# A change to a kernel

A Trainium2 kernel in raw Bass. Each change is traced through the code before it is run; then its result is given, and at the end why.

## The inputs

From the reference program:

~~~python
D_MODEL = 1024
BATCH = 1
SEQ = 256
DEPTH = 2
N_MIXERS = 4
HEAD_DIM = 64
N_HEADS = D_MODEL // HEAD_DIM
ROPE_THETA = 10000.0
RMS_EPS = 1e-6
NEG_INF = -1e30
ATTN_QBLOCK = 128
MOBA_BLOCK = 256
MOBA_TOPK = 3
MOBA_QCHUNK = 32
MLA_HEADS = N_HEADS
MLA_Q_LORA = 3 * D_MODEL // 8
MLA_KV_LORA = D_MODEL // 4
MLA_NOPE = HEAD_DIM
MLA_ROPE = HEAD_DIM // 2
MLA_V = HEAD_DIM
DIL_GROUPS = ((128, 1), (512, 4), (2048, 16))
DIL_HEADS = N_HEADS
DIL_BLOCK = 128
SB_HEADS = N_HEADS
SB_QBLOCK = 128
D_FF = ((8 * D_MODEL // 3 + 255) // 256) * 256
CONV_WIDTH = 3
CHUNK = 64
N_MIXERS_2 = 2
POOL_WINDOWS = (2, 4, 8, 16)
POOL_GROUPS = len(POOL_WINDOWS)
POOL_GW = D_MODEL // POOL_GROUPS
N_HEADS_2 = 16
HEAD_DIM_2 = D_MODEL // N_HEADS_2
LEFT_CHUNKS = 8
BAND_CHUNKS = LEFT_CHUNKS + 1
BAND = BAND_CHUNKS * CHUNK
REL_CLIP = 256
D_FF_2 = 2816
CONV_W = 3
N_A = (DEPTH + 1) // 2
N_B = DEPTH // 2
EPS = 1e-6
_drawn_inputs = setup_inputs
def setup_inputs(seed=0):
    out = dict(first_inputs(seed))
    for name, value in second_inputs(seed + 1).items():
        if name != "x":
            out[name + "_2"] = value
    return out
def setup_inputs(seed=0):
    import zlib
    import numpy as np
    out = dict(_drawn_inputs(seed))
    spreads = {}
    factors = {'norm_mix': 4.531,
     'b_q_norm': 8.0,
     'b_kv_norm': 8.0,
     'ffn_conv_b': 3.134,
     'mix_norm_2': 3.622,
     'ffn_norm_2': 3.356,
     'pool_b_2': 2.757,
     'attn_q_norm_2': 8.0,
     'attn_k_norm_2': 8.0,
     'attn_rel_bias_2': 5.712,
     'ffn_conv_b_2': 4.837}
    for name, (base, spread) in spreads.items():
        noise = np.random.default_rng([zlib.crc32(name.encode()), seed]).standard_normal(out[name].shape)
        drawn = base * np.exp(spread * noise) if base else spread * noise
        out[name] = jnp.asarray(drawn.astype(out[name].dtype))
    for name, factor in factors.items():
        out[name] = (out[name] * factor).astype(out[name].dtype)
    return out
~~~

## The kernel

This version passes the check below. Parts that the changes do not touch are left out, as marked.

~~~python
from contextlib import ExitStack
import numpy as np
import concourse.bass as bass
from concourse import mybir
F32 = mybir.dt.float32
F32R = mybir.dt.float32r
I32 = mybir.dt.int32
ALU = mybir.AluOpType
ACT = mybir.ActivationFunctionType
AX_X = mybir.AxisListType.X
S, D, KD = 256, 1024, 8
NF = 22
NG = 4
UNIT = 2048
RAW, RING = 3, 5
LOOK = 2
EPS = 1e-6
MAGIC = 1597463007.0
VECS = [("norm_mix", 16), ("norm_ffn", 16), ("norm_final", 8), ("mix_norm_2", 16), ("ffn_norm_2", 16),
        ("pool_b", 8), ("pool_scale", 8), ("b_q_norm", 3), ("b_kv_norm", 2), ("q_norm", 1), ("k_norm", 1),
        ("conv_w", 4 * 3 * NF), ("conv_b", 4 * NF)]
VEC_AT, VEC_N = {}, 0
# ... lines 23 to 25 left out
CONSTS = [("ident", 128), ("cos0", 128), ("sin0", 128), ("cos1", 64), ("sin1", 64), ("mask0", 384),
          ("mask3", 384)]
CON_AT, CON_N = {}, 0
# ... lines 29 to 33 left out
    def qkv(name):
        unit = lambda part, g: plan.append((name, part * 4 + g, KD, 256))
        for g in range(4):
            for part in (1, 0, 2):
                unit(part, g)
    def out(name):
        for m in range(4):
            plan.append((name, m, KD, 256))
    def ffn(layer):
        for i in range(11):
            plan.append((f"gate{layer}", i, KD, 256))
            plan.append((f"up{layer}", i, KD, 256))
        for m in range(4):
            for c, nk in enumerate((8, 8, 6)):
                plan.append((f"down{layer}_{c}", m, nk, 256))
# ... lines 49 to 65 left out
class Engine:
    def __init__(self, name, sem):
        self.name, self.sem, self.n, self.queue, self.seen = name, sem, 0, [], {}
    def wait(self, *tokens):
        for t in tokens:
            if t is None:
                continue
            sem, value = t
            if self.seen.get(id(sem), 0) < value:
                self.seen[id(sem)] = value
                self.queue.append(lambda e, sem=sem, value=value: e.wait_ge(sem, value))
    def do(self, fn, *tokens):
        self.wait(*tokens)
        self.n += 1
        self.queue.append(lambda e: fn(e).then_inc(self.sem, 1))
        return (self.sem, self.n)
    def quiet(self, fn, *tokens):
        self.wait(*tokens)
        self.queue.append(fn)
    def now(self):
        return (self.sem, self.n)
    def play(self, e):
        for fn in self.queue:
            fn(e)
def build(nc, dram, out):
    plan = unit_plan()
    with ExitStack() as ctx:
        def sb(name, shape, dt=F32, stack=ctx):
            return stack.enter_context(nc.sbuf_tensor(name, shape, dt))
        def sem(name):
            return ctx.enter_context(nc.semaphore(name))
        PE = Engine("pe", sem("s_pe"))
        AC = Engine("act", sem("s_act"))
        DV = Engine("dve", sem("s_dve"))
        PO = Engine("pool", sem("s_pool"))
        SP = Engine("sp", sem("s_sp"))
# ... lines 102 to 156 left out
        bank = [ctx.enter_context(nc.psum_tensor(f"bank{i}", [128, 512], F32)) for i in range(4)]
        SB = ctx.enter_context(nc.psum_tensor("SB", [128, 2, 512], F32))
        TB = ctx.enter_context(nc.psum_tensor("TB", [128, 2, 512], F32))
        def cst(name):
            n = dict(CONSTS)[name]
            return con[:, CON_AT[name]:CON_AT[name] + n]
        def vcol(name, i):
            return vec[:, VEC_AT[name] + i:VEC_AT[name] + i + 1]
# ... lines 165 to 171 left out
        def load_unit():
            n = stream["dma"]
            if n >= len(plan):
                return
            name, i, nk, w = plan[n]
            SP.wait(lo_t.get(n - RAW))
            SP.quiet(lambda e: e.dma_start(raw[n % RAW][:, 0:nk * w], dram[name][i]).then_inc(s_raw[n % RAW], 16))
            stream["dma"] += 1
        def raw_here(n):
            return (s_raw[n % RAW], 16 * (n // RAW + 1))
        def split_hi():
            n = stream["hi"]
            if n >= len(plan) or (n >= RING and n - RING not in used):
                return False
            _, _, nk, w = plan[n]
            hi_t[n] = AC.do(lambda e: e.activation(whi[n % RING][:, 0:nk * w], raw[n % RAW][:, 0:nk * w], ACT.Copy),
                            raw_here(n), used.get(n - RING))
            stream["hi"] += 1
            return True
        def split_lo():
            n = stream["lo"]
            if n >= stream["hi"]:
                return
            _, _, nk, w = plan[n]
            lo_t[n] = DV.do(lambda e: e.tensor_tensor(wlo[n % RING][:, 0:nk * w], raw[n % RAW][:, 0:nk * w],
                                                      whi[n % RING][:, 0:nk * w].bitcast(F32), ALU.subtract),
                            hi_t[n], raw_here(n), used.get(n - RING))
            stream["lo"] += 1
            load_unit()
        def ahead(n):
            if lazy["on"]:
                ready(n)
                lazy["n"] = n
                return
            while stream["hi"] < n + LOOK + 2 and split_hi():
                if stream["hi"] > 1:
                    split_lo()
            while stream["lo"] < min(stream["hi"], n + LOOK + 1):
                split_lo()
        lazy = {"on": False, "n": 0}
        def catch_up():
            if stream["hi"] < lazy["n"] + LOOK + 2:
                split_hi()
            if stream["lo"] < min(stream["hi"], lazy["n"] + LOOK + 1):
                split_lo()
        def ready(n):
            while stream["lo"] <= n:
                if stream["hi"] <= stream["lo"]:
                    assert split_hi()
                split_lo()
        def unit(n):
            _, _, nk, w = plan[n]
            r = n % RING
            return (whi[r][:, 0:nk * w].rearrange("p (k n) -> p k n", k=nk),
                    wlo[r][:, 0:nk * w].rearrange("p (k n) -> p k n", k=nk))
        at = {"unit": 0}
        def next_unit():
            at["unit"] += 1
            return at["unit"] - 1
        free = [[] for _ in range(4)]
        turn = {"n": 0}
        held = set()
        def take():
            while True:
                b = turn["n"] % 4
                turn["n"] += 1
                if b not in held:
                    return b
        def hold():
            b = take()
            held.add(b)
            return b
        def three(po, ah, al, bh, bl, start, stop, tokens=(), done=False):
            PE.quiet(lambda e: e.matmul(po, ah, bh, start=start, stop=False, skip_group_check=True), *tokens)
            PE.quiet(lambda e: e.matmul(po, ah, bl, start=False, stop=False, skip_group_check=True))
            last = lambda e: e.matmul(po, al, bh, start=False, stop=stop, skip_group_check=True)
            if done:
                return PE.do(last)
            PE.quiet(last)
        def tensorT(n, b, k0, k1, ch_t, act_h, act_l, first, last, kk=0, mt=2):
            wh, wl = unit(n)
            po = bank[b][:, :].rearrange("p (m s) -> p m s", m=2)
            tok = None
            for k in range(k0, k1):
                for m in range(mt):
                    end = last and k == k1 - 1
                    waits = [hi_t[n], lo_t[n], *ch_t(k + kk)] + (free[b] if first and k == k0 and m == 0 else [])
                    tok = three(po[:, m, :], wh[:, k, m * 128:(m + 1) * 128], wl[:, k, m * 128:(m + 1) * 128],
                                act_h[:, k + kk, :], act_l[:, k + kk, :],
# ... lines 261 to 265 left out
        def split_x_hi(k, gain, gi):
            g = vcol(gain, gi) if isinstance(gain, str) else gain[:, gi:gi + 1]
            a = AC.do(lambda e: e.activation(xh[:, k, :], xT[:, k, :], ACT.Copy, scale=g), x_t[k], t_vec, PE.now())
            def low():
                d = DV.do(lambda e: e.scalar_tensor_tensor(out=xl[:, k, :], in0=xT[:, k, :], scalar=g,
                                                           in1=xh[:, k, :].bitcast(F32), op0=ALU.mult,
                                                           op1=ALU.subtract), a)
                xs_t[k] = [a, d]
            return low
        def split_x(k, gain, gi):
            split_x_hi(k, gain, gi)()
# ... lines 277 to 286 left out
            def add():
                ss_t["t"] = sq_free["t"] = DV.do(
                    lambda e: e.tensor_tensor(ssum[:, :, :], ssum[:, :, :], dst[:, :, :], ALU.add), a, ss_t["t"])
# ... lines 290 to 292 left out
        def scaled_squares(c):
            dst = ssum2 if c == 0 else sq2
            for m in range(2):
                a = AC.do(lambda e, m=m: e.activation(dst[:, m, :], xT[:, 2 * c + m, :], ACT.Square,
                                                      scale=vcol("norm_final", 2 * c + m)), x_t[2 * c + m],
                          ss2["sq"], t_vec)
            ss2["t"] = a if c == 0 else DV.do(lambda e: e.tensor_tensor(ssum2[:, :, :], ssum2[:, :, :], sq2[:, :, :],
                                                                        ALU.add), a, ss2["t"])
            ss2["sq"] = ss2["t"] if c else None
        def rsqrt(v, y, t, tok):
            tok = DV.do(lambda e: e.tensor_scalar(t.bitcast(I32), v.bitcast(I32), 1, None,
                                                  ALU.logical_shift_right), tok)
            tok = DV.do(lambda e: e.tensor_scalar(y.bitcast(I32), t.bitcast(I32), -1.0, MAGIC, ALU.mult,
                                                  ALU.add), tok)
            for _ in range(3):
                tok = DV.do(lambda e: e.scalar_tensor_tensor(out=t, in0=y, scalar=-0.5, in1=v, op0=ALU.mult,
                                                             op1=ALU.mult), tok)
                tok = DV.do(lambda e: e.tensor_tensor(t, t, y, ALU.mult), tok)
                tok = DV.do(lambda e: e.scalar_tensor_tensor(out=y, in0=t, scalar=1.5, in1=y, op0=ALU.add,
                                                             op1=ALU.mult), tok)
            return tok
# ... lines 314 to 316 left out
        def token_sums(src, dst, tok):
            for h in range(2):
                for c in range(2):
                    fn = lambda e, h=h, c=c: e.matmul(dst[:, h:h + 1], src[:, c, h * 128:(h + 1) * 128],
                                                      ones[:, 0:1], start=(h == 0 and c == 0), stop=(c == 1),
                                                      skip_group_check=True)
                    if h == 1 and c == 1:
                        return PE.do(fn)
                    PE.quiet(fn, tok, t_ones, *s_free["t"])
        def rms_col():
            m = token_sums(ssum, SB[:, 0, :], ss_t["t"])
            v = DV.do(lambda e: e.tensor_scalar(rv, SB[:, 0, 0:2], 1.0 / D, EPS, ALU.mult, ALU.add), m, AC.now(),
                      PE.now())
            s_free["t"] = [v]
            r_t["col"] = rsqrt(rv, rcol, rt, v)
        def rms_row(col=None, row=None, q=0):
            col = rcol if col is None else col
            row = rb if row is None else row
            for h in range(2):
                t = DV.do(lambda e, h=h: e.tensor_scalar(dg[:, h, :], ident, col[:, h:h + 1], None, ALU.mult),
                          r_t["col"], t_con, PE.now())
            PE.quiet(lambda e: e.matmul(TB[:, q, 0:128], ones[:, :], dg[:, 0, :], start=True, stop=True,
                                        skip_group_check=True), t, *tb_free["t"])
            m = PE.do(lambda e: e.matmul(TB[:, q, 128:256], ones[:, :], dg[:, 1, :], start=True, stop=True,
                                         skip_group_check=True))
            r_t["row"] = DV.do(lambda e: e.tensor_copy(row[:, :], TB[:, q, 0:256]), m)
            tb_free["t"] = [r_t["row"]]
        def residual(b, c, tok, gain=None, gi=0, sums=True):
            r = DV.do(lambda e: e.tensor_tensor(xT[:, 2 * c:2 * c + 2, :].rearrange("p k s -> p (k s)"),
                                                bank[b][:, :], xT[:, 2 * c:2 * c + 2, :].rearrange("p k s -> p (k s)"),
                                                ALU.add), tok, *xs_t[2 * c], *xs_t[2 * c + 1], AC.now())
            free[b] = [r]
            x_t[2 * c] = x_t[2 * c + 1] = r
            if sums:
# ... lines 351 to 356 left out
        def ffn(layer, func, next_gain, next_gi, sums=True):
# ... lines 358 to 365 left out
            def evacuate(i, bg, bu, tg, tu, top):
# ... lines 367 to 370 left out
                d0 = DV.do(lambda e: e.tensor_tensor(g[:, :, 2:S + 2], pg, rbb, ALU.mult), tg, r_t["row"], pads,
                           conv_read.get(i - 2))
                free[bg] = [d0]
                rest = late.pop(0)() if late else None
                a0 = AC.do(lambda e: e.activation(ct[:, 0, :], g[:, 0, 0:S], ACT.Identity, scale=cw(0, 2 * i),
                                                  bias=cb(2 * i)), d0)
                a1 = AC.do(lambda e: e.activation(ct[:, 1, :], g[:, 1, 0:S], ACT.Identity, scale=cw(0, 2 * i + 1),
                                                  bias=cb(2 * i + 1)), d0)
                if rest:
# ... lines 380 to 386 left out
                d1 = DV.do(lambda e: e.tensor_tensor(ub[:, :, :], pu, rbb, ALU.mult), tu)
                free[bu] = [d1]
                for tap in (1, 2):
                    for m, a in ((0, a0), (1, a1)):
# ... lines 391 to 402 left out
                def finish():
                    d3 = DV.do(lambda e: e.tensor_tensor(hb[:, :, :], ct[:, :, :], ub[:, :, :], ALU.mult), a2, d1,
                               hs_t[2 * i - 1][0])
                    tk = {}
                    def high():
                        tk["a"] = AC.do(lambda e: e.activation(hh[:, 2 * i:2 * i + 2, :], hb[:, :, :], ACT.Copy), d3)
                    def low():
                        d4 = DV.do(lambda e: e.tensor_tensor(hl[:, 2 * i:2 * i + 2, :], hb[:, :, :],
                                                             hh[:, 2 * i:2 * i + 2, :].bitcast(F32), ALU.subtract),
                                   tk["a"])
                        hs_t[2 * i] = hs_t[2 * i + 1] = [tk["a"], d4]
                    return high, low
# ... lines 415 to 450 left out
        def natural(n, banks, act_h, act_l, act_t, halves=None):
# ... lines 452 to 454 left out
            for h in (range(2) if halves is None else halves):
# ... lines 456 to 458 left out
                for k in range(nk):
                    waits = [hi_t[n], lo_t[n], *act_t(k)] + (free[b] if k == 0 and new else [])
                    sl = slice(h * 128, (h + 1) * 128)
                    tok = three(po, act_h[:, k, sl], act_l[:, k, sl], wh[:, k, :], wl[:, k, :],
# ... lines 463 to 465 left out
        def stat(i, j):
            return small[:, 3 + i, 4 * (j % 3):4 * (j % 3) + 4]
# ... lines 468 to 471 left out
        v_t = {}
        def scores(j, heads, scale, mask, m_t):
            sc, mxs, nms, lsum = scs[j % 3], stat(0, j), stat(1, j), stat(2, j)
            for a, (q, k, toks) in enumerate(heads):
                PE.quiet(lambda e, a=a, q=q, k=k: e.matmul(SB[:, a, 0:128], q[:, 0:128], k[:, 0:128], start=True,
                                                           stop=True, skip_group_check=True), *toks, *s_free["t"])
                m = PE.do(lambda e, a=a, q=q, k=k: e.matmul(SB[:, a, 128:384], q[:, 128:256], k[:, 0:256],
                                                            start=True, stop=True, skip_group_check=True))
            d = DV.do(lambda e: e.scalar_tensor_tensor(out=sc[:, :, :], in0=SB[:, :, 0:384], scalar=scale, in1=mask,
                                                       op0=ALU.mult, op1=ALU.add), m, *m_t, *sc_free[j % 3])
            s_free["t"] = [d]
            d1 = DV.do(lambda e: e.tensor_reduce(mxs[:, 0:2], sc[:, :, 0:128], AX_X, ALU.max), d)
            d2 = DV.do(lambda e: e.tensor_reduce(mxs[:, 2:4], sc[:, :, 128:384], AX_X, ALU.max), d)
            d3 = DV.do(lambda e: e.tensor_scalar(nms, mxs, -1.0, None, ALU.mult), d1, d2)
            for a in range(2):
                for h, sl in ((0, slice(0, 128)), (1, slice(128, 384))):
                    x = AC.do(lambda e, a=a, h=h, sl=sl: e.activation(
                        sc[:, a, sl], sc[:, a, sl], ACT.Exp, bias=nms[:, 2 * h + a:2 * h + a + 1],
                        accum_out=lsum[:, 2 * h + a:2 * h + a + 1]), d3)
            p_t[j] = x
        def normalize(j):
            sc, lsum, linv = scs[j % 3], stat(2, j), stat(3, j)
            d = DV.do(lambda e: e.reciprocal(linv, lsum), p_t[j])
            for a in range(2):
                for h, sl in ((0, slice(0, 128)), (1, slice(128, 384))):
                    x = DV.do(lambda e, a=a, h=h, sl=sl: e.tensor_scalar(
                        sc[:, a, sl], sc[:, a, sl], linv[:, 2 * h + a:2 * h + a + 1], None, ALU.mult), d)
            p_t[j] = x
        def transposes(j):
            sc = scs[j % 3]
            for a in range(2):
                for c in range(3):
                    m = PE.do(lambda e, a=a, c=c: e.transpose(TB[:, a, c * 128:(c + 1) * 128],
                                                              sc[:, a, c * 128:(c + 1) * 128], ident),
                              p_t[j], *tb_free["t"])
            sc_free[j % 3] = [m]
            x = AC.do(lambda e: e.activation(pt[:, :, :], TB[:, :, 0:384], ACT.Copy), m, *pt_free["t"])
            tb_free["t"] = [x]
            pt_t[j] = x
        def values(j):
            b = take()
            for a in range(2):
                o = slice(64 * a, 64 * a + 64)
                col = slice((2 * j + a) * 64, (2 * j + a) * 64 + 64)
                PE.quiet(lambda e, a=a, o=o, col=col: e.matmul(bank[b][o, 0:128], vv[:, 0, col], pt[:, a, 0:128],
                                                               start=True, stop=True, skip_group_check=True),
                         pt_t[j], *v_t[j // 2], *free[b])
                PE.quiet(lambda e, a=a, o=o, col=col: e.matmul(bank[b][o, 128:256], vv[:, 0, col], pt[:, a, 128:256],
                                                               start=True, stop=False, skip_group_check=True))
# ... lines 521 to 523 left out
            pt_free["t"] = [m]
            a_ = AC.do(lambda e: e.activation(oh[:, j, :], bank[b][:, 0:256], ACT.Copy), m)
            d_ = DV.do(lambda e: e.tensor_tensor(ol[:, j, :], bank[b][:, 0:256], oh[:, j, :].bitcast(F32),
                                                 ALU.subtract), a_)
            free[b] = [a_, d_]
            o_t[j] = [a_, d_]
        def project_out(gain, gi, sums=True):
            n0, n1_ = next_unit(), next_unit()
            bb = [None, None]
            st = {}
            ow = lambda k: o_t[k]
            def piece(ks):
                def run():
                    for k in ks:
                        if k == 0:
                            ahead(n0)
                            ahead(n1_)
                            st["b"] = (hold(), hold())
                        b0, b1 = st["b"]
                        st["t0"] = tensorT(n0, b0, k, k + 1, ow, oh, ol, k == 0, k == KD - 1)
                        st["t1"] = tensorT(n1_, b1, k, k + 1, ow, oh, ol, k == 0, k == KD - 1)
                return run
            def finish():
                used[n0] = used[n1_] = st["t1"]
                held.clear()
                ready(n0 + 5)
                for c in (2, 3):
                    n = next_unit()
                    b = take()
                    t = used[n] = tensorT(n, b, 0, KD, ow, oh, ol, True, True)
                    if c == 2:
                        residual(st["b"][0], 0, st["t1"], gain, gi, sums)
                        residual(st["b"][1], 1, st["t1"], gain, gi, sums)
                    residual(b, c, t, gain, gi, sums)
            return (lambda ks: piece(ks)()), finish
        def heads_mixer(kind, gain, gi):
            last = {}
            rc = {}
            def begin():
                rms_col()
                if kind == 0:
                    for h in range(2):
                        for nm, c in (("cos0", 0), ("sin0", 1)):
                            rc["t"] = DV.do(lambda e, h=h, nm=nm, c=c: e.tensor_scalar(
                                crs[:, c, h, :], cst(nm)[:, h * 64:(h + 1) * 64], rcol[:, h:h + 1], None, ALU.mult),
                                r_t["col"], t_con)
            def group(g):
                ns, st = {}, {}
                def half(part, h):
                    def run():
                        if h == 0:
                            ns[part] = next_unit()
                        n = ns[part]
                        if h == 0:
                            ahead(n)
                            st[part] = hold()
                        st[part, h] = natural(n, [st[part]], xh, xl, lambda k: xs_t[k], halves=[h])[0]
                        if h == 1:
                            used[n] = st[part, 1]
                            held.discard(st[part])
                            if g == 0 and part == 1:
                                begin()
                            evacuate(part)
                    return run
                def evacuate(part):
                    b, t = st[part], st[part, 1]
                    if part == 2:
                        for h in range(2):
                            a = AC.do(lambda e, h=h: e.activation(vv[:, h, g * 256:(g + 1) * 256],
                                                                  bank[b][:, h * 256:(h + 1) * 256], ACT.Copy,
                                                                  scale=rcol[:, h:h + 1]), t, r_t["col"])
                        free[b] = [a]
                        v_t[g] = [a]
                        return
                    dst = n1 if part == 0 else n2
                    flat = dst[:, :, 0:256]
                    if kind == 0:
                        tmp = rtmp
                        ps = bank[b][:, :].rearrange("p (t h d) -> p t h d", t=2, h=4)
                        fl = flat.rearrange("p t (h d) -> p t h d", h=4)
                        tm = tmp[:, :, 0:256].rearrange("p t (h d) -> p t h d", h=4)
                        wide = lambda c, lo, n: crs[:, c, :, lo:lo + n].unsqueeze(2).to_broadcast([128, 2, 4, n])
                        for q in range(2):
                            src = slice(32 - 32 * q, 64 - 32 * q)
                            d1 = DV.do(lambda e, q=q, src=src: e.tensor_tensor(
                                tm[:, :, :, 32 * q:32 * q + 32], ps[:, :, :, src], wide(1, 32 * q, 32), ALU.mult),
                                t, rc["t"], last.get("tmp"))
                        for h in range(2):
                            d0 = DV.do(lambda e, h=h: e.tensor_tensor(
                                fl[:, h], ps[:, h], crs[:, 0, h, :].unsqueeze(1).to_broadcast([128, 4, 64]),
                                ALU.mult), t, rc["t"], last.get(part))
                        free[b] = [d0, d1]
                        d = DV.do(lambda e: e.tensor_tensor(flat, flat, tmp[:, :, 0:256], ALU.add), d0, d1)
                        last["tmp"] = d
                        st["n", part] = d
                    else:
                        for h in range(2):
                            a = AC.do(lambda e, h=h: e.activation(flat[:, h, :], bank[b][:, h * 256:(h + 1) * 256],
                                                                  ACT.Copy, scale=rcol[:, h:h + 1]),
                                      t, r_t["col"], last.get(part))
                        free[b] = [a]
                        x = AC.do(lambda e: e.activation(rtmp[:, :, 0:256], flat, ACT.Square), a, last.get("tmp"))
                        ss = small[:, 7, 0:8]
                        vs = small[:, 8, 0:8]
                        ys = small[:, 9 + part, 0:8]
                        tt = small[:, 11, 0:8]
                        d = DV.do(lambda e: e.tensor_reduce(
                            ss.rearrange("p (t h) -> p t h", t=2),
                            rtmp[:, :, 0:256].rearrange("p t (h d) -> p t h d", h=4), AX_X, ALU.add), x)
                        last["tmp"] = d
                        d = DV.do(lambda e: e.tensor_scalar(vs, ss, 1.0 / 64, EPS, ALU.mult, ALU.add), d)
                        d = rsqrt(vs, ys, tt, d)
                        for h in range(2):
                            f4 = flat[:, h, :].rearrange("p (h d) -> p h d", h=4)
                            st["n", part] = DV.do(lambda e, h=h, f4=f4: e.tensor_tensor(
                                f4, f4, ys[:, 4 * h:4 * h + 4].unsqueeze(2).to_broadcast([128, 4, 64]), ALU.mult), d)
                def turn_over(part):
                    def run():
                        src = n1 if part == 0 else n2
                        dst = (qT if part == 0 else kT)[g % 2]
                        b = take()
                        for c in range(2):
                            for h in range(2):
                                m = PE.do(lambda e, c=c, h=h: e.transpose(
                                    bank[b][:, c * 256 + h * 128:c * 256 + (h + 1) * 128],
                                    src[:, h, c * 128:(c + 1) * 128], ident), st["n", part], t_con, *free[b])
                        last[part] = m
                        kw = {"scale": vcol("q_norm" if part == 0 else "k_norm", 0)} if kind == 3 else {}
                        a = AC.do(lambda e: e.activation(dst[:, :, :].rearrange("p c s -> p (c s)"), bank[b][:, :],
                                                         ACT.Copy, **kw), m, PE.now())
                        free[b] = [a]
                        tt_t[g, part] = a
                    return run
                def bias():
                    if kind == 3:
                        load = (s_bias[0], 16 * (g + 1))
                        SP.wait(bw_free["t"], bm_t.get(g - 1))
                        SP.quiet(lambda e: e.dma_start(bw[0][:, :, :], dram["bias"][g]).then_inc(s_bias[0], 16))
                        m3 = cst("mask3")
                        p0 = PO.do(lambda e: e.tensor_tensor(
                            bm[g % 2][:, :, 0:128], bw[0][:, :, 128:256],
                            m3[:, 0:128].unsqueeze(1).to_broadcast([128, 4, 128]), ALU.add),
                            load, t_con, sc_read[g - 2] if g >= 2 else None)
                        p1 = PO.do(lambda e: e.tensor_tensor(
                            bm[g % 2][:, :, 128:384], bw[0][:, :, :],
                            m3[:, 128:384].unsqueeze(1).to_broadcast([128, 4, 256]), ALU.add))
                        bm_t[g] = p1
                return half, turn_over, bias
            tt_t, bm_t, sc_read = {}, {}, {}
            bw_free = {"t": PE.now()}
            def pair_heads(j):
                g, c = j // 2, j % 2
                tk = [tt_t[g, 0], tt_t[g, 1]]
                return [(qT[g % 2][64 * a:64 * a + 64, c, :], kT[g % 2][64 * a:64 * a + 64, c, :], tk)
                        for a in range(2)]
            def mask_of(j):
                if kind == 0:
                    return cst("mask0").unsqueeze(1).to_broadcast([128, 2, 384]), [t_con]
                g, c = j // 2, j % 2
                return bm[g % 2][:, 2 * c:2 * c + 2, :], [bm_t[g]]
            groups = [group(g) for g in range(NG)]
            half, turn_over, bias = groups[0]
            bias()
            for p in (half(1, 0), half(1, 1), half(0, 0), half(0, 1), half(2, 0), turn_over(1), half(2, 1),
                      groups[1][0](1, 0)):
                p()
            def slots_of(g):
                turn_q = groups[g][1](0)
                if g == 3:
                    return [[turn_q], [groups[3][0](2, 1)], [], []]
                half, turn_over, bias = groups[g + 1]
                bias()
                after = groups[g + 2][0](1, 0) if g < 2 else half(2, 0)
                v = [half(2, 0)], [turn_over(1), half(2, 1)]
                if g == 2:
                    v = [], [turn_over(1)]
                return [[half(1, 1), turn_q], [half(0, 0)], [], [], [half(0, 1)], *v, [after]]
            sc_free[0] = sc_free[1] = sc_free[2] = [PE.now()]
            weave(slots_of, pair_heads, 0.125, mask_of, gain, gi, sc_read)
        def weave(slots_of, pair_heads, scale, mask_of, gain, gi, sc_read):
            def run(pieces):
                for p in pieces:
                    p()
            def step(j, slots):
                if j >= 1:
                    normalize(j - 1)
                run(slots[0])
                if j >= 2:
                    transposes(j - 2)
                scores(j, pair_heads(j), scale, *mask_of(j))
                run(slots[1])
                catch_up()
                if j >= 2:
                    values(j - 2)
                run(slots[2])
                catch_up()
                run(slots[3])
            lazy["on"], lazy["n"] = True, at["unit"] - 1
            for g in range(3):
                slots = slots_of(g)
                step(2 * g, slots[0:4])
                step(2 * g + 1, slots[4:])
                sc_read[g] = DV.now()
            slots = slots_of(3)
            step(6, slots)
            wo, finish = project_out(gain, gi)
            step(7, [[], [lambda: wo([0, 1])], [lambda: wo([2, 3])], [lambda: wo([4])]])
            normalize(7)
            transposes(6)
            wo([5])
            values(6)
            transposes(7)
            catch_up()
            wo([6])
            values(7)
            wo([7])
            lazy["on"] = False
            finish()
        def latent_mixer(gain, gi):
            tcol = small[:, 12, 0:4]
            c_t = {}
            banks_of = {}
            ns = [next_unit() for _ in range(3)]
            ahead(ns[0])
            for i, n in enumerate(ns):
                ahead(n)
                w = plan[n][3]
                b = take()
                t = used[n] = natural(n, [b], xh, xl, lambda k: xs_t[k])[-1]
                if i == 0:
                    rms_col()
                for h in range(2):
                    a = AC.do(lambda e, h=h, b=b, i=i, w=w: e.activation(
                        cc[:, h, i * 256:i * 256 + w], bank[b][:, h * 256:h * 256 + w], ACT.Copy,
                        scale=rcol[:, h:h + 1]), t, r_t["col"])
                free[b] = [a]
                c_t[i] = a
                if i:
                    latent_chunks(c_t[i - 1], (0, 1) if i == 1 else (2, 3))
            latent_chunks(c_t[2], (4,))
            lv, ly, lt = small[:, 13, 0:4], small[:, 14, 0:4], small[:, 15, 0:4]
            for h in range(2):
                AC.do(lambda e, h=h: e.activation(n1[:, 0, 0:384], cc[:, h, 0:384], ACT.Square,
                                                  accum_out=tcol[:, h:h + 1]), c_t[2], AC.now())
                a = AC.do(lambda e, h=h: e.activation(n1[:, 1, 0:256], cc[:, h, 384:640], ACT.Square,
                                                      accum_out=tcol[:, 2 + h:3 + h]), AC.now())
            d = DV.do(lambda e: e.tensor_scalar(lv[:, 0:2], tcol[:, 0:2], 1.0 / 384, EPS, ALU.mult, ALU.add), a)
            d = DV.do(lambda e: e.tensor_scalar(lv[:, 2:4], tcol[:, 2:4], 1.0 / 256, EPS, ALU.mult, ALU.add), a)
            l_t = rsqrt(lv, ly, lt, d)
            cs, sn = (cst(x).rearrange("p (t d) -> p t d", t=2) for x in ("cos1", "sin1"))
            krs = cc[:, :, 640:672]
            d = DV.do(lambda e: e.tensor_tensor(kr[:, :, :], krs, cs, ALU.mult), c_t[2], t_con)
            tmp = rtmp[:, :, 0:32]
            d1 = DV.do(lambda e: e.tensor_tensor(tmp[:, :, 0:16], krs[:, :, 16:32], sn[:, :, 0:16], ALU.mult))
            d1 = DV.do(lambda e: e.tensor_tensor(tmp[:, :, 16:32], krs[:, :, 0:16], sn[:, :, 16:32], ALU.mult))
            kr_t = DV.do(lambda e: e.tensor_tensor(kr[:, :, :], kr[:, :, :], tmp, ALU.add), d, d1)
            kr_p = PO
            last = {}
            tt_t = {}
            def group(g):
                st = {}
                def q_half(h):
                    def run():
                        if h == 0:
                            st["nq"] = next_unit()
                            ahead(st["nq"])
                        b = take()
                        nq = st["nq"]
                        t = natural(nq, [b, b], ch, cl, lambda k: cs_t[k], halves=[h])[0]
                        if h == 1:
                            used[nq] = t
                        a = AC.do(lambda e: e.activation(n1[:, h, :], bank[b][:, 0:384], ACT.Copy,
                                                         scale=ly[:, h:h + 1]), t, l_t, last.get("q"))
                        free[b] = [a]
                        if h == 1:
                            nr = n1[:, :, :].rearrange("p t (h d) -> p t h d", h=4)[:, :, :, 64:96]
                            tm = rtmp[:, :, 0:128].rearrange("p t (h d) -> p t h d", h=4)
                            wide = lambda x, lo, n: x[:, :, lo:lo + n].unsqueeze(2).to_broadcast([128, 2, 4, n])
                            d1 = DV.do(lambda e: e.tensor_tensor(tm[:, :, :, 0:16], nr[:, :, :, 16:32],
                                                                 wide(sn, 0, 16), ALU.mult), a, DV.now())
                            d1 = DV.do(lambda e: e.tensor_tensor(tm[:, :, :, 16:32], nr[:, :, :, 0:16],
                                                                 wide(sn, 16, 16), ALU.mult))
                            for tt in range(2):
                                d0 = DV.do(lambda e, tt=tt: e.tensor_tensor(
                                    nr[:, tt], nr[:, tt], cs[:, tt, :].unsqueeze(1).to_broadcast([128, 4, 32]),
                                    ALU.mult), d1)
                            for tt in range(2):
                                d = DV.do(lambda e, tt=tt: e.tensor_tensor(nr[:, tt], nr[:, tt], tm[:, tt],
                                                                           ALU.add), d0, d1)
                            st["q"] = d
                    return run
                def kv_half(h):
                    def run():
                        if h == 0:
                            st["nkv"] = next_unit()
                            ahead(st["nkv"])
                        b = take()
                        nkv = st["nkv"]
                        t = natural(nkv, [b, b], ch[:, 3:5, :], cl[:, 3:5, :], lambda k: cs_t[3 + k], halves=[h])[0]
                        if h == 1:
                            used[nkv] = t
                        pv = bank[b][:, :].rearrange("p (h d) -> p h d", h=4)
                        k4 = n2[:, h, :].rearrange("p (h d) -> p h d", h=4)
                        d = DV.do(lambda e: e.tensor_scalar(k4[:, :, 0:64], pv[:, :, 0:64], ly[:, 2 + h:3 + h],
                                                            None, ALU.mult), t, l_t, last.get("k"))
                        a = AC.do(lambda e: e.activation(
                            vv[:, h, g * 256:(g + 1) * 256].rearrange("p (h d) -> p h d", h=4), pv[:, :, 64:128],
                            ACT.Copy, scale=ly[:, 2 + h:3 + h]), t, l_t, d)
                        free[b] = [a]
                        p = PO.do(lambda e: e.tensor_copy(k4[:, :, 64:96],
                                                          kr[:, h, :].unsqueeze(1).to_broadcast([128, 4, 32])),
                                  kr_t, last.get("k"))
                        st["k", h] = [d, p]
                        v_t[g] = [a]
                    return run
                def turn_over(part, c):
                    def run():
                        src = n1 if part == 0 else n2
                        dst = (qM if part == 0 else kM)[g % 2]
                        b = take()
                        toks = [st["q"]] if part == 0 else st["k", 0] + st["k", 1]
                        for a_ in range(2):
                            for h in range(2):
                                hd = 2 * c + a_
                                m = PE.do(lambda e, a_=a_, h=h, hd=hd: e.transpose(
                                    bank[b][0:96, a_ * 256 + h * 128:a_ * 256 + (h + 1) * 128],
                                    src[:, h, hd * 96:(hd + 1) * 96], ident), *toks, t_con, *free[b])
                        last["q" if part == 0 else "k"] = m
                        flat = dst[:, 2 * c:2 * c + 2, :].rearrange("p c s -> p (c s)")
                        if part == 0:
                            a = AC.do(lambda e: e.activation(flat, bank[b][0:96, :], ACT.Copy), m, PE.now())
                        else:
                            a = DV.do(lambda e: e.tensor_copy(flat, bank[b][0:96, :]), m, PE.now())
                        free[b] = [a]
                        tt_t[g, part, c] = a
                    return run
                return q_half, kv_half, turn_over
            def pair_heads(j):
                g, c = j // 2, j % 2
                tk = [tt_t[g, 0, c], tt_t[g, 1, c]]
                return [(qM[g % 2][:, 2 * c + a, :], kM[g % 2][:, 2 * c + a, :], tk) for a in range(2)]
            mask_of = lambda j: (cst("mask0").unsqueeze(1).to_broadcast([128, 2, 384]), [t_con])
            groups = [group(g) for g in range(NG)]
            q, kv, turn = groups[0]
            for p in (q(0), q(1), kv(0), kv(1), turn(0, 0), turn(1, 0), turn(0, 1), turn(1, 1), groups[1][0](0)):
                p()
            def slots_of(g):
                if g == 3:
                    return [[], [], [], []]
                q, kv, turn = groups[g + 1]
                after = [groups[g + 2][0](0)] if g < 2 else []
                return [[q(1)], [kv(0)], [], [],
                        [kv(1)], [turn(0, 0), turn(0, 1)], [turn(1, 0)], [turn(1, 1), *after]]
            weave(slots_of, pair_heads, 96 ** -0.5, mask_of, gain, gi, {})
        cs_t = {}
        def latent_chunks(tok, chunks):
            for c in chunks:
                b = take()
                for h in range(2):
                    m = PE.do(lambda e, h=h, c=c, b=b: e.transpose(bank[b][:, h * 128:(h + 1) * 128],
                                                                   cc[:, h, c * 128:(c + 1) * 128], ident),
                              tok, t_con, *free[b])
                g = vcol("b_q_norm", c) if c < 3 else vcol("b_kv_norm", c - 3)
                a = AC.do(lambda e, c=c, b=b, g=g: e.activation(ch[:, c, :], bank[b][:, 0:256], ACT.Copy, scale=g), m)
                d = DV.do(lambda e, c=c, b=b, g=g: e.scalar_tensor_tensor(
                    out=cl[:, c, :], in0=bank[b][:, 0:256], scalar=g, in1=ch[:, c, :].bitcast(F32), op0=ALU.mult,
                    op1=ALU.subtract), a)
                free[b] = [a, d]
                cs_t[c] = [a, d]
        gg, bs = small[:, 7, 0:8], small[:, 8, 0:8]
        def pool_gains():
            v = lambda name: vec[:, VEC_AT[name]:VEC_AT[name] + 8]
            DV.do(lambda e: e.tensor_tensor(gg, v("norm_final"), v("mix_norm_2"), ALU.mult), t_vec)
            t = DV.do(lambda e: e.tensor_tensor(bs, v("pool_b"), v("pool_scale"), ALU.mult))
            AC.wait(t)
            SP.wait(PE.now(), AC.now(), DV.now(), PO.now())
            SP.quiet(lambda e: e.dma_start(wins[:, :, :], dram["win"]).then_inc(s_win, 16))
        def pool_mixer(next_gain, next_gi):
            n = next_unit()
            wh, wl = unit(n)
            done_t = {}
            def product(g):
                b = take()
                for k in (2 * g, 2 * g + 1):
                    for h in range(2):
                        sl = slice(h * 128, (h + 1) * 128)
                        t = three(bank[b][:, h * 256:(h + 1) * 256], xh[:, k, sl], xl[:, k, sl], wh[:, k, :],
                                  wl[:, k, :], start=(k == 2 * g and h == 0), stop=(k == 2 * g + 1),
                                  tokens=[hi_t[n], lo_t[n], *xs_t[k], *free[b]],
                                  done=(k == 2 * g + 1 and h == 1))
                done_t[g] = (b, t)
            product(0)
            product(1)
            t1 = token_sums(ssum, SB[:, 0, :], ss_t["t"])
            t2 = token_sums(ssum2, SB[:, 1, :], ss2["t"])
            product(2)
            product(3)
            used[n] = done_t[3][1]
            va, ra, ta = small[:, 4, 0:4], small[:, 5, 0:4], small[:, 6, 0:4]
            d = DV.do(lambda e: e.tensor_scalar(va[:, 0:2], SB[:, 0, 0:2], 1.0 / D, EPS, ALU.mult, ALU.add), t1)
            d2 = DV.do(lambda e: e.tensor_scalar(va[:, 2:4], SB[:, 1, 0:2], 1.0 / D, None, ALU.mult), t2)
            s_free["t"] = [d, d2]
            d = DV.do(lambda e: e.scalar_tensor_tensor(out=va[:, 2:4], in0=va[:, 0:2], scalar=EPS, in1=va[:, 2:4],
                                                       op0=ALU.mult, op1=ALU.add), d, d2)
            r_t["col"] = rsqrt(va, ra, ta, d)
            rms_row(ra, rb, 0)
            z_t = {}
            for g in range(NG):
                b, t = done_t[g]
                for h in range(2):
                    z_t[g] = AC.do(lambda e, g=g, h=h, b=b: e.activation(
                        zz[:, h, g * 256:(g + 1) * 256], bank[b][:, h * 256:(h + 1) * 256], ACT.Copy,
                        scale=ra[:, 2 + h:3 + h]), t, r_t["col"], PE.now())
                free[b] = [z_t[g]]
            t_win = (s_win, 16)
            for g in range(NG):
                b = take()
                for m in range(2):
                    ch_ = slice(g * 256 + m * 128, g * 256 + (m + 1) * 128)
                    PE.quiet(lambda e, g=g, m=m, b=b, ch_=ch_: e.matmul(
                        bank[b][:, m * 256:(m + 1) * 256], zz[:, 0, ch_], wins[:, g, 0:256], start=(m == 0),
                        stop=False, skip_group_check=True), z_t[g], t_win, *free[b])
                    t = PE.do(lambda e, g=g, m=m, b=b, ch_=ch_: e.matmul(
                        bank[b][:, m * 256 + 128:(m + 1) * 256], zz[:, 1, ch_], wins[:, g, 256:384], start=False,
                        stop=True, skip_group_check=True))
                done_t[g] = (b, t)
            row_t, x0_t = r_t["row"], {}
            rbb = rb[:, :].unsqueeze(1).to_broadcast([128, 2, S])
            for g in range(NG):
                E = DV if g < 2 else PO
                x0_t[g] = E.do(lambda e, g=g: e.tensor_tensor(xT[:, 2 * g:2 * g + 2, :], xT[:, 2 * g:2 * g + 2, :],
                                                              rbb, ALU.mult), row_t, *xs_t[2 * g],
                               *xs_t[2 * g + 1], ss_t["t"], ss2["t"])
            for k in range(KD):
                x_t[k] = DV.do(lambda e, k=k: e.tensor_scalar(xT[:, k, :], xT[:, k, :], vcol("norm_final", k),
                                                              bs[:, k:k + 1], ALU.mult, ALU.add), x0_t[k // 2])
            def join(g):
                b, t = done_t[g]
                for m, k in ((0, 2 * g), (1, 2 * g + 1)):
                    x_t[k] = DV.do(lambda e, k=k, m=m, b=b: e.scalar_tensor_tensor(
                        out=xT[:, k, :], in0=bank[b][:, m * 256:(m + 1) * 256], scalar=vcol("pool_scale", k),
                        in1=xT[:, k, :], op0=ALU.mult, op1=ALU.add), t, x_t[k])
                free[b] = [x_t[2 * g + 1]]
            for g in range(NG):
                join(g)
                lows = [split_x_hi(k, next_gain, next_gi + k) for k in (2 * g, 2 * g + 1)]
                add = squares(g, later=True)
                if g:
                    behind()
                behind = lambda lows=lows, add=add: [fn() for fn in (*lows, add)]
            behind()
        load_unit()
        SP.quiet(lambda e: e.dma_start(xT[:, 4:8, :], dram["x"][:, 4:8, :]).then_inc(s_x2, 16))
        load_unit()
        load_unit()
        SP.quiet(lambda e: e.dma_start(con[:, :], dram["con"]).then_inc(s_con, 16))
        for k in range(KD):
            x_t[k] = t_x if k < 4 else t_x2
        for k in range(4):
            split_x(k, "norm_mix", k)
        ready(0)
        for k in range(4, KD):
            split_x(k, "norm_mix", k)
        ready(1)
        for c in range(4):
            squares(c)
        heads_mixer(0, "norm_ffn", 0)
        ffn(0, ACT.Gelu, "norm_mix", 8)
        latent_mixer("norm_ffn", 8)
        pool_gains()
        ffn(1, ACT.Gelu, gg, 0, sums=2)
        pool_mixer("ffn_norm_2", 0)
        ffn(2, ACT.Silu, "mix_norm_2", 8)
        heads_mixer(3, "ffn_norm_2", 8)
        ffn(3, ACT.Silu, None, 0)
        SP.wait(*x_t)
        SP.quiet(lambda e: e.dma_start(out, xT[:, :, :]).then_inc(s_out, 16))
        SP.quiet(lambda e: e.wait_ge(s_out, 16))
        block = ctx.enter_context(nc.Block())
        @block.sync
        def _(e):
            SP.play(e)
        @block.scalar
        def _(e):
            AC.play(e)
        @block.vector
        def _(e):
            DV.play(e)
        @block.gpsimd
        def _(e):
            PO.play(e)
        @block.tensor
        def _(e):
            PE.play(e)
def lay_units(w, cols, nk=None):
    k, n = w.shape
    v = w.reshape(k // 128, 128, n // cols, cols)
    return np.ascontiguousarray(v.transpose(2, 1, 0, 3)).reshape(n // cols, 128, k // 128 * cols)
def chan(v):
    return np.ascontiguousarray(v.reshape(-1, 128).T)
def constants():
    def rope(dim):
        inv = np.float32(10000.0) ** (-np.arange(0, dim, 2, dtype=np.float32) / np.float32(dim))
        ang = np.arange(S, dtype=np.float32)[:, None] * inv[None, :].astype(np.float32)
        c, s = np.cos(ang).astype(np.float32), np.sin(ang).astype(np.float32)
        lay = lambda a: a.reshape(2, 128, dim).transpose(1, 0, 2).reshape(128, 2 * dim)
        return lay(np.concatenate([c, c], 1)), lay(np.concatenate([-s, s], 1))
# ... lines 1031 to 1040 left out
def windows():
    src, dst = np.arange(S)[:, None], np.arange(S)[None, :]
    both = []
    for w in (2, 4, 8, 16):
        a = np.where((src <= dst) & (src > dst - w), 1.0 / np.minimum(dst + 1, w), 0.0) - np.eye(S)
        both.append(np.concatenate([a[0:128], a[128:256, 128:256]], 1))
    return np.ascontiguousarray(np.stack(both, 1), dtype=np.float32)
def kernel(**inputs):
# ... lines 1049 to 1083 left out
    dram = {k: nc.dram_tensor(f"in_{k}", v.shape, mybir.dt.from_np(v.dtype), kind="ExternalInput").ap()
            for k, v in a.items()}
    out = nc.dram_tensor("out_0", (128, KD, S), F32, kind="ExternalOutput").ap()
# ... lines 1087 to 1091 left out
~~~

## The check

Each version is built for the chip and then run in the instruction-level simulator with its race detector on. The run must end, and the outputs must be finite and agree with the reference within bounds. A version can fail by a data race, a semaphore race, a deadlock, NaN or inf, wrong values, a read of memory that it has not written, or a refusal by the build. The simulator fills memory that was never written with NaN and refuses most reads of bytes that still belong to an earlier tile.

## Change 1, to the kernel above

~~~diff
--- before.py
+++ after.py
@@ -707,9 +707,9 @@
             def step(j, slots):
                 if j >= 1:
                     normalize(j - 1)
-                run(slots[0])
                 if j >= 2:
                     transposes(j - 2)
+                run(slots[0])
                 scores(j, pair_heads(j), scale, *mask_of(j))
                 run(slots[1])
                 catch_up()
@@ -824,11 +824,11 @@
                             used[nkv] = t
                         pv = bank[b][:, :].rearrange("p (h d) -> p h d", h=4)
                         k4 = n2[:, h, :].rearrange("p (h d) -> p h d", h=4)
-                        d = DV.do(lambda e: e.tensor_scalar(k4[:, :, 0:64], pv[:, :, 0:64], ly[:, 2 + h:3 + h],
-                                                            None, ALU.mult), t, l_t, last.get("k"))
+                        d = AC.do(lambda e: e.activation(k4[:, :, 0:64], pv[:, :, 0:64], ACT.Copy,
+                                                         scale=ly[:, 2 + h:3 + h]), t, l_t, last.get("k"))
                         a = AC.do(lambda e: e.activation(
                             vv[:, h, g * 256:(g + 1) * 256].rearrange("p (h d) -> p h d", h=4), pv[:, :, 64:128],
-                            ACT.Copy, scale=ly[:, 2 + h:3 + h]), t, l_t, d)
+                            ACT.Copy, scale=ly[:, 2 + h:3 + h]), t, l_t)
                         free[b] = [a]
                         p = PO.do(lambda e: e.tensor_copy(k4[:, :, 64:96],
                                                           kr[:, h, :].unsqueeze(1).to_broadcast([128, 4, 32])),
~~~

### Trace

1. The hunks, in order.
   - `step`: `transposes(j - 2)` now comes before `run(slots[0])`. It touches TB, `scs[(j-2) % 3]`, `pt`, `tb_free`, `pt_free`, `sc_free` and the PE and AC queues.
   - `kv_half`, first write: `d` becomes an AC activation. It reads `pv[:, :, 0:64]` in PSUM bank b and `ly[:, 2 + h:3 + h]`, and writes `k4[:, :, 0:64]` in `n2`.
   - `kv_half`, second write: `a` into `vv` loses its wait on `d`.

2. Operands of the move. `transposes(j-2)` reads `p_t[j-2]`. For j=2 that is `p_t[0]`, set by `scores(0)` and replaced by `normalize(0)` in step 1. For j=7 it is `p_t[5]`, normalized in step 6. For j=0 and 1 nothing is emitted. Every token exists before the call.

3. Can `pt` be overwritten early? The AC copy waits `*pt_free["t"]`. At j=4, `values(1)` ran in step 3 and set it to its last matmul. `values(2)` comes later in step 4. In both orders exactly one values call separates two transposes calls, so the wait covers the previous reader.

4. Can slot 0 disturb TB or a ring? In the heads mixer slot 0 is `[half(1,1), turn_q]` for even j and `[half(0,1)]` for odd j; at j=6 only `turn_q`, at j=7 empty. In the latent mixer it is `q(1)` or `kv(1)`. These take banks from `bank` and never TB. `transposes` calls neither `take()` nor `hold()`, so bank rotation is unchanged. It changes neither `used` nor `stream`, so each `ahead` makes the same splits. `rms_row` also uses TB but is not called in the weave.

5. Does any snapshot shrink? `turn_over` waits `m, PE.now()`, and `m` is its own last transpose; the count only grows with the moved instructions. `scores(j)` needs `sc_free[j % 3]`, set by `transposes(j-3)` in step j-1 for j from 3 to 7. `sc_read[g] = DV.now()` is taken at the step's end and keeps its place after the score reads.

6. Could the new order deadlock? PE now meets `p_t[j-2]` before slot 0's matmuls. That token is a DV instruction emitted a step earlier. The AC copy waits for transposes already emitted. All new waits point back in emission order, so no cycle forms.

7. Is the new AC operand legal? `pv` is `[128, 4, 128]` from a 512-column bank, and the slice is `[128, 4, 64]`. `k4` comes from 384 columns as `[128, 4, 96]`, so its slice also has 64 columns per head. ScalarE reads PSUM and writes SBUF, and takes a `[128,1]` scale. The neighbour `a` uses the same form. Copy with scale is the same multiply as before.

8. Who writes `ly` first? `rsqrt(lv, ly, lt, d)` on DV returns `l_t`, and the new `d` waits for it. Columns 2 and 3 are filled for h=0 and h=1. No printed line rewrites row 14 afterwards.

9. Is `n2` still safe at the first trip? `last.get("k")` is None for g=0. The earlier mixer's `n2` was read by PE transposes that waited for DV. The new `d` waits `t`, a later PE count, which covers those reads and, through them, the writes. `natural` is partly left out, but its printed waits include `*act_t(k)`. For g=1, `last["k"]` is the final transpose of group 0, and it holds back AC. For g=3 it is group 2's.

10. Does the transpose see the new write? `st["k", h] = [d, p]` now carries the AC token, and `turn_over(1, c)` waits `st["k", 0] + st["k", 1]`. PO's `k4[:, :, 64:96]` is disjoint from the AC columns, and `p` keeps its own waits.

11. The removed wait on `d` kept the DV read and the AC read of one bank apart. The Trainium skill's PSUM page says two engines in one bank and quadrant at once collide; here both reads are on ScalarE, a strict FIFO queue. Does `free[b] = [a]` still cover the first read? Its token is the AC count after both increments, so a waiter needs `d`'s increment too.

12. Did `a` inherit protection for `vv` from DV? The previous mixer's `vv` readers are PE matmuls, covered by `t`. `l_t` covers DV work up to the rsqrt, and printed DV work after it does not touch `vv`. Later AC writes carry their own tokens: `n1` has `last.get("q")`, `sc` and `lsum` have `d3`, `oh` has its matmul, and `whi` has `used`. Buffer aliasing sits in left-out allocations and cannot be checked; later owners of `n2` bytes would have to follow the PE transposes, which now wait for AC.

13. No fault is found. The riskiest new access is the AC write of `n2` beside the AC read of a bank freed only by `a`; it closes at `st["k", h] = [d, p]` and at the shared count in `free[b] = [a]`. The forecast is that the version passes, with hidden aliasing the remaining doubt.

Verdict before the run: it passes the check (chance of passing: 93 in 100).

### Result

The version passed the check.

## Why change 1 passed

A near version failed with a data race:

~~~text
PsumBankConflict: PSUM bank conflict (core 0): DVE READ(bank2) and the earlier Activation READ(bank2) both use PSUM bank 2, partitions 0-31, and nothing orders them: the earlier instruction is Activation instruction #220 and engine DVE is only synchronized with Activation instructions through #219.
Prior Instruction I-862 : ACT Activation wait:S[s_pe]>=225 out=[dt.float32@vv_set:[[2048, 128], [1, 256]]] in=[dt.float32@bank2_set+64:[[512, 128], [128, 4], [1, 64]], 0, dt.float32@small_set+226:[[256, 128], [1, 1]], 0] func=ActivationFunctionType.Copy  update:S[s_act]++1
[cut]
~~~

From that version to this one:

~~~diff
--- before.py
+++ after.py
@@ -825,10 +825,10 @@
                         pv = bank[b][:, :].rearrange("p (h d) -> p h d", h=4)
                         k4 = n2[:, h, :].rearrange("p (h d) -> p h d", h=4)
-                        d = DV.do(lambda e: e.tensor_scalar(k4[:, :, 0:64], pv[:, :, 0:64], ly[:, 2 + h:3 + h],
-                                                            None, ALU.mult), t, l_t, last.get("k"))
+                        d = AC.do(lambda e: e.activation(k4[:, :, 0:64], pv[:, :, 0:64], ACT.Copy,
+                                                         scale=ly[:, 2 + h:3 + h]), t, l_t, last.get("k"))
                         a = AC.do(lambda e: e.activation(
                             vv[:, h, g * 256:(g + 1) * 256].rearrange("p (h d) -> p h d", h=4), pv[:, :, 64:128],
                             ACT.Copy, scale=ly[:, 2 + h:3 + h]), t, l_t)
-                        free[b] = [a, d]
+                        free[b] = [a]
                         p = PO.do(lambda e: e.tensor_copy(k4[:, :, 64:96],
                                                           kr[:, h, :].unsqueeze(1).to_broadcast([128, 4, 32])),
~~~

The easiest place to break is the bank that `kv_half` reads twice, through `pv[:, :, 0:64]` and `pv[:, :, 64:128]`. In the near version the first read is a DV `tensor_scalar` and the second an AC activation waiting only `t, l_t`. The message names that pair: the DVE read of bank2 and Activation #220, whose input starts at `bank2_set+64` and whose output is `vv_set`, with DVE synchronized only through #219. `free[b] = [a, d]` there guards the next user of the bank, not the two reads against each other.

The kernel before the change had the same two engines, but `a` waited `d`, so the reads were ordered. In this version both reads are `AC.do`, and `d` and `a` follow each other on one queue, so no pair of engines is left there. `free[b] = [a]` suffices because each `AC.do` adds 1 to the same semaphore on completion: `a`'s value needs `d`'s increment too. The transposes still get `d` through `st["k", h] = [d, p]`.

The rule is that two engines in one bank and quadrant must be ordered, two reads included. The message states it, and the Trainium skill's PSUM page says the same of the chip.

The trace in hindsight. The forecast was right. Step 11 decided it, with both reads on ScalarE and one count behind `free[b]`; steps 8 and 10 closed the operand and the consumer. Step 3 holds: from `transposes(0)` at j=2 to `transposes(7)` in the closing lines of `weave`, exactly one values call stands between each two transposes calls. `transposes(0)` has no earlier call in its mixer, and the move leaves the `pt_free` value it waits on unchanged, since slot 0 never sets it. Step 9 leans partly on `natural`, and step 12 leaves buffer aliasing open; the pass settles both for the simulator's check, not for the chip.

To carry over. When two reads of one PSUM bank and quadrant sit on different engines, check that they are ordered, reads included; when a change puts both on ScalarE, check that every consumer of the first is held behind its count or the last one's.
